# A change to a kernel

A Trainium2 kernel in raw Bass for eight cores. Each change is traced through the code before it is run; then its result is given, and at the end why.

## The inputs

From the reference program:

~~~python
D_MODEL = 1024
BATCH = 1
SEQ = 2048
DEPTH = 1
CHUNK = 64
Q_BLOCK = 128
D_MIX = D_MODEL
SB_HEAD_DIM = 64
SB_HEADS = (D_MIX // 2) // SB_HEAD_DIM
SB_W = SB_HEADS * SB_HEAD_DIM
MLA_V_DIM = 64
MLA_HEADS = (D_MIX - SB_W) // MLA_V_DIM
MLA_W = MLA_HEADS * MLA_V_DIM
MLA_NOPE_DIM = 64
MLA_ROPE_DIM = 32
MLA_QK_DIM = MLA_NOPE_DIM + MLA_ROPE_DIM
MLA_Q_RANK = (3 * D_MODEL) // 8
MLA_KV_RANK = D_MODEL // 4
ROPE_BASE = 10000.0
IN_SPLITS = (SB_W, SB_W, SB_W, MLA_Q_RANK, MLA_KV_RANK, MLA_ROPE_DIM)
D_IN = sum(IN_SPLITS)
D_FF = 4 * D_MODEL
LN_EPS = 1e-5
RMS_EPS = 1e-6
DEEPNORM_ALPHA = (2.0 * DEPTH) ** 0.25
DEEPNORM_BETA = (8.0 * DEPTH) ** -0.25
N_MOD = 6
kernel_name = "hybrid_sb_mla_deepnorm_adaln_block"
_drawn_inputs = setup_inputs
def setup_inputs(seed: int = 0) -> dict:
    key = jax.random.key(seed)
    ks = jax.random.split(key, 24)
    f32 = jnp.float32
    nrm = lambda k, shape, s: jax.random.normal(k, shape, f32) * s
    L, D = DEPTH, D_MODEL
    x = jax.random.normal(ks[0], (BATCH, SEQ, D), f32)
    c = jax.random.normal(ks[1], (BATCH, D), f32)
    ln_in_g = 1.0 + nrm(ks[2], (D,), 0.02)
    ln_in_b = nrm(ks[3], (D,), 0.02)
    w_ada = nrm(ks[4], (L, D, N_MOD * D), 0.1 * D ** -0.5)
    b_ada = nrm(ks[5], (L, N_MOD * D), 0.02)
    w_in_qk = nrm(ks[6], (L, D, 2 * SB_W), D ** -0.5)
    w_in_v = nrm(ks[7], (L, D, SB_W), D ** -0.5) * DEEPNORM_BETA
    w_in_lat = nrm(ks[8], (L, D, MLA_Q_RANK + MLA_KV_RANK + MLA_ROPE_DIM), D ** -0.5)
    w_in = jnp.concatenate([w_in_qk, w_in_v, w_in_lat], axis=-1)
    q_norm_g = 1.0 + nrm(ks[9], (L, MLA_Q_RANK), 0.02)
    kv_norm_g = 1.0 + nrm(ks[10], (L, MLA_KV_RANK), 0.02)
    w_uq = nrm(ks[11], (L, MLA_Q_RANK, MLA_HEADS * MLA_QK_DIM), MLA_Q_RANK ** -0.5)
    w_uk = nrm(ks[12], (L, MLA_KV_RANK, MLA_HEADS * MLA_NOPE_DIM), MLA_KV_RANK ** -0.5)
    w_uv = nrm(ks[13], (L, MLA_KV_RANK, MLA_HEADS * MLA_V_DIM), MLA_KV_RANK ** -0.5) * DEEPNORM_BETA
    w_ukv = jnp.concatenate([w_uk, w_uv], axis=-1)
    w_o = nrm(ks[14], (L, D_MIX, D), D_MIX ** -0.5) * DEEPNORM_BETA
    ln1_g = 1.0 + nrm(ks[15], (L, D), 0.02)
    ln1_b = nrm(ks[16], (L, D), 0.02)
    w_up = nrm(ks[17], (L, D, D_FF), D ** -0.5)
    w_down = nrm(ks[18], (L, D_FF, D), D_FF ** -0.5) * DEEPNORM_BETA
    ln2_g = 1.0 + nrm(ks[19], (L, D), 0.02)
    ln2_b = nrm(ks[20], (L, D), 0.02)
    return {"x": x, "c": c, "ln_in_g": ln_in_g, "ln_in_b": ln_in_b,
            "w_ada": w_ada, "b_ada": b_ada, "w_in": w_in,
            "q_norm_g": q_norm_g, "kv_norm_g": kv_norm_g, "w_uq": w_uq, "w_ukv": w_ukv,
            "w_o": w_o, "ln1_g": ln1_g, "ln1_b": ln1_b,
            "w_up": w_up, "w_down": w_down, "ln2_g": ln2_g, "ln2_b": ln2_b}
def setup_inputs(seed=0):
    import zlib
    import numpy as np
    out = dict(_drawn_inputs(seed))
    spreads = {}
    factors = {'ln_in_b': 2.769,
     'q_norm_g': 8.0,
     'kv_norm_g': 8.0,
     'w_uq': 3.2,
     'ln1_g': 2.744,
     'ln1_b': 2.737,
     'ln2_g': 2.84,
     'ln2_b': 2.95}
    for name, (base, spread) in spreads.items():
        noise = np.random.default_rng([zlib.crc32(name.encode()), seed]).standard_normal(out[name].shape)
        drawn = base * np.exp(spread * noise) if base else spread * noise
        out[name] = __import__('jax').numpy.asarray(drawn.astype(out[name].dtype))
    for name, factor in factors.items():
        out[name] = (out[name] * factor).astype(out[name].dtype)
    return out
~~~

## The kernel

This version passes the check below. Parts that the changes do not touch are left out, as marked.

~~~python
from contextlib import ExitStack
import numpy as np
import concourse.bass as bass
from concourse import mybir
ALU = mybir.AluOpType
ACT = mybir.ActivationFunctionType
AX = mybir.AxisListType
F32 = mybir.dt.float32
F32R = mybir.dt.float32r
CORES = 8
P = 128
SEQ = 2048
OWN = SEQ // CORES
D = 1024
KD = D // P
TG = 512
NG = SEQ // TG
TILES = SEQ // P
OT = OWN // P
HEADS = 8
HD = 64
ROPE = 32
QK = HD + ROPE
SBW = HEADS * HD
Q_RANK = 384
KV_RANK = 256
KQ = Q_RANK // P
KV = KV_RANK // P
LATW = KV_RANK + 2 * ROPE
# ... lines 30 to 37 left out
C_AT, LNG_AT, LNB_AT, LN1G_AT, LN1B_AT, ADA_AT, KVG_AT, QG_AT = 0, 8, 16, 24, 32, 40, 88, 90
CONST_COLS = 93
SHIFT1, SCALE1, GATE1, SHIFT2, SCALE2, GATE2 = range(6)
class Chain:
    def __init__(self, eng, sem):
        self.eng, self.sem, self.n = eng, sem, 0
    def step(self, instruction):
        self.n += 1
        instruction.then_inc(self.sem, 1)
        self.eng.wait_ge(self.sem, self.n)
class Scope:
# ... lines 49 to 57 left out
    def sb(self, name, shape, dtype=F32):
        return self.ctx.enter_context(self.nc.sbuf_tensor(f"{self.phase}_{name}", shape, dtype))
    def psum(self, name, shape):
        return self.ctx.enter_context(self.nc.psum_tensor(f"{self.phase}_{name}", shape, F32))
    def sem(self, name):
        self.sems.append(self.nc.alloc_semaphore(f"{self.phase}_{name}"))
        return self.sems[-1]
    def block(self):
        return self.ctx.enter_context(self.nc.Block())
def at_least(eng, sem, count):
    if count > 0:
        eng.wait_ge(sem, count)
def products(pe, out, wh, wl, xh, xl, first, last):
    pe.matmul(out, wh, xh, start=first, stop=False)
    pe.matmul(out, wl, xh, start=False, stop=False)
    return pe.matmul(out, wh, xl, start=False, stop=last)
def layer_norm_moments(nc, own, x, stats, moments):
    nc.vector.bn_stats(stats[:, 0, :], x[:, 0:512])
    own.step(nc.vector.bn_stats(stats[:, 1, :], x[:, 512:1024]))
    own.step(nc.vector.bn_aggr(moments, stats[:, :, :].rearrange("p a b -> p (a b)")))
def refine_rsqrt(nc, own, rstd, var, root, tmp):
    own.step(nc.vector.reciprocal(rstd, root))
    own.step(nc.vector.tensor_tensor(tmp, rstd, rstd, ALU.mult))
    own.step(nc.vector.scalar_tensor_tensor(out=tmp, in0=tmp, scalar=-0.5, in1=var, op0=ALU.mult, op1=ALU.mult))
    own.step(nc.vector.scalar_tensor_tensor(out=rstd, in0=tmp, scalar=1.5, in1=rstd, op0=ALU.add, op1=ALU.mult))
# ... lines 83 to 129 stand in the diff
            nc.scalar.activation(c_sig[:, :], cols[:, C_AT:C_AT + KD], ACT.Sigmoid).then_inc(c_sigmoid, 1)
            act.wait_ge(var_made, 1)
            nc.scalar.activation(root[:, :], var[:, :], ACT.Sqrt).then_inc(root_made, 1)
# ... lines 133 to 194 stand in the diff
    half, g = i // NG, NG - 1 - i % NG
    source = W["k"][4 * half:4 * half + 4, :, g * TG:(g + 1) * TG].rearrange("h p t -> p h t")
    eng.dma_start(stick_keys(R, i).bitcast(F32), source).then_inc(R["k_loaded"][i % 2], 16)
def phase_keys(nc, T, W, R, A):
    BANKS = 5
    JOBS = 20
    LAT, SBK, SBV, LATE = 0, 4, 8, 12
    OWN_G, OQ, OLAT, OPAIR, OROT, OWN_JOBS = NG, 0, 4, 6, 10, 12
# ... lines 203 to 217 stand in the diff
        lat_h, lat_l = (s.sb(n, [P, KV, TG], F32R) for n in ("lat_h", "lat_l"))
        keys = s.sb("keys", [P, 2, 2, TG], F32R)
        vals = s.sb("vals", [P, 2, HEADS, 2 * HD], F32R)
        rot = s.sb("rot", [3 * ROPE, TG], F32R)
        table = s.sb("table", [P, 4, 2 * ROPE])
        table_own = s.sb("table_own", [P, 2, OWN])
# ... lines 224 to 239 stand in the diff
        keys_stored = [s.sem(f"keys_stored{i}") for i in range(2)]
        vals_stored = [s.sem(f"vals_stored{i}") for i in range(2)]
        rot_stored = s.sem("rot_stored")
        dve_own = s.sem("dve_own")
        block = s.block()
        cols = R["cols"]
        FIRST = 4 + 4 + 2
        ADA = 4 * KD
# ... lines 248 to 270 left out
        def weight_raw(i):
            piece = raw[:, piece_of(i) % SLOTS, :]
            whole = 8 <= i < FIRST or i >= OWN_U
            return piece if whole else piece.rearrange("p (k n) -> p k n", k=KD)
# ... lines 275 to 320 left out
        def _(sp):
# ... lines 322 to 365 left out
            for g in range(NG):
# ... lines 367 to 376 left out
                last = g == NG - 1
# ... lines 378 to 416 left out
        def _(act):
            def weight_high(i):
                n = piece_of(i)
                act.wait_ge(raw_loaded[n % SLOTS], 16 * (n // SLOTS + 1))
                if OWN_Q <= i < OWN_C:
                    act.wait_ge(job_done, (NG - 1) * JOBS + SBV)
                elif OWN_C <= i < OWN_U:
                    act.wait_ge(job_done, (NG - 1) * JOBS + LATE)
                elif i >= OWN_U:
                    act.wait_ge(job_done, OWN_G * JOBS + OLAT)
                nc.scalar.activation(weight_target(i, True), weight_raw(i), ACT.Copy).then_inc(w_high, 1)
            def slice_high(g, k):
                act.wait_ge(turn_read, turn(g, k) + 1)
                if g and k == 0:
                    act.wait_ge(job_done, (g - 1) * JOBS + LATE)
                if g and k == KD:
                    act.wait_ge(job_done, g * JOBS)
                nc.scalar.activation(high_of(g, k), h_f[:, read(g, k) % F_RING, 0:columns_of(g)], ACT.Copy).then_inc(turn_high, 1)
            def rotary_high(g):
                u = turn(g, KD + KV)
                act.wait_ge(turned, u + 1)
# ... lines 438 to 440 left out
                nc.scalar.activation(rot[0:ROPE, :], flat, ACT.Copy).then_inc(turn_high, 1)
            def key_high(g, j):
                q = pair_slot(g, j)
                act.wait_ge(job_done, g * JOBS + j + 1)
                at_least(act, keys_stored[q % 2], 16 * (q // 2))
                nc.scalar.activation(keys[0:HD, q % 2, 0, :], ps[0:HD, j % BANKS, :], ACT.Copy)
                nc.scalar.activation(keys[HD:P, q % 2, 1, :], ps[HD:P, j % BANKS, :], ACT.Copy).then_inc(job_high, 1)
            def value_high(g, j):
                r = value_slot(g, j)
                act.wait_ge(job_done, g * JOBS + j + 1)
                at_least(act, vals_stored[r % 2], 16 * (r // 2))
                nc.scalar.activation(vals[:, r % 2, :, 0:HD], ps[:, j % BANKS, :].rearrange("p (h n) -> p h n", h=HEADS), ACT.Copy).then_inc(job_high, 1)
            def query_high(j):
                q = pair_slot(OWN_G, j)
                act.wait_ge(job_done, OWN_G * JOBS + j + 1)
                if j < OLAT:
                    act.wait_ge(keys_stored[q % 2], 16 * (q // 2))
                to = queries_at(j)
                for half in range(2):
                    rows = slice(half * HD, (half + 1) * HD)
                    other = slice((1 - half) * HD, (2 - half) * HD)
                    nc.scalar.activation(to[other, half, 0:OWN], ps[rows, j % BANKS, 0:OWN], ACT.Copy)
                    out = nc.scalar.activation(to[rows, half, 0:OWN], ps[rows, j % BANKS, 0:OWN], ACT.Copy)
                out.then_inc(job_high, 1)
            def squares(g, j, t, width):
# ... lines 466 to 486 stand in the diff
                    if j == SBV:
                        slice_high(g, KD)
                        slice_high(g, KD + 1)
                    value_high(g, j)
                    if j == SBV + 1:
                        rotary_high(g)
                    if g == NG - 1:
                        weight_high(OWN_Q + j - SBV)
# ... lines 495 to 515 left out
            for j in range(OROT, OWN_JOBS):
                r = value_slot(OWN_G, j)
                act.wait_ge(rot_made, j - OROT + 1)
                act.wait_ge(vals_stored[r % 2], 16 * (r // 2))
                nc.scalar.activation(vals[:, r % 2, 0:2, :].rearrange("p a b -> p (a b)"), junk[:, 0:OWN], ACT.Copy).then_inc(job_high, 1)
        @block.gpsimd
        def _(pool):
            def weight_low(i):
                pool.wait_ge(w_high, i + 1)
                nc.gpsimd.tensor_tensor(weight_target(i, False), weight_raw(i), weight_target(i, True).bitcast(F32), ALU.subtract).then_inc(w_low, 1)
# ... lines 526 to 533 stand in the diff
            for g in range(NG):
                slice_low(g, KD)
                slice_low(g, KD + 1)
                if g == NG - 1:
                    for i in range(OWN_Q, OWN_C):
                        weight_low(i)
                for k in range(KD):
                    slice_low(g + 1, k)
# ... lines 542 to 548 left out
        def _(dve):
            own = Chain(dve, dve_own)
            def slice_read(g, k):
                u, v = turn(g, k), read(g, k)
                dve.wait_ge(turned, u + 1)
                at_least(dve, turn_low, v - F_RING + 1)
                to = h_f[:, v % F_RING, 0:columns_of(g)]
                source = ps_t[:, u % 2, :, :].rearrange("p a b -> p (a b)")[:, 0:columns_of(g)]
                if k < KD:
                    step = nc.vector.tensor_scalar(to, source, R["g1"][:, k:k + 1], R["b1"][:, k:k + 1], ALU.mult, ALU.add)
                else:
                    gain = (QG_AT if g == OWN_G else KVG_AT) + k - KD
                    step = nc.vector.tensor_scalar(to, source, cols[:, gain:gain + 1], None, ALU.mult)
                step.then_inc(turn_read, 1)
            def rotary_low(g):
                u = turn(g, KD + KV)
                dve.wait_ge(turn_high, u + 1)
                nc.vector.tensor_tensor(rot[ROPE:2 * ROPE, :], ps_t[0:ROPE, u % 2, :, :].rearrange("p a b -> p (a b)"), rot[0:ROPE, :].bitcast(F32), ALU.subtract).then_inc(turn_read, 1)
            def latent_scale(g, width):
                own.step(nc.vector.tensor_scalar(lvar[:, :], ssq[:, :], 1.0 / width, RMS_EPS, ALU.mult, ALU.add))
                dve.sem_inc(lvar_made, 1)
                dve.wait_ge(lroot_made, g + 1)
                refine_rsqrt(nc, own, lrstd[:, :], lvar[:, :], lroot[:, :], tmp[:, :])
            def normalise_latents(g):
# ... lines 573 to 578 left out
                dve.sem_inc(latn_made, 1)
            def key_low(g, j):
                q = pair_slot(g, j)
                dve.wait_ge(job_high, g * JOBS + j + 1)
                nc.vector.tensor_tensor(keys[HD:P, q % 2, 0, :], ps[0:HD, j % BANKS, :], keys[0:HD, q % 2, 0, :].bitcast(F32), ALU.subtract)
                nc.vector.tensor_tensor(keys[0:HD, q % 2, 1, :], ps[HD:P, j % BANKS, :], keys[HD:P, q % 2, 1, :].bitcast(F32), ALU.subtract).then_inc(job_low, 1)
            def value_low(g, j):
                r = value_slot(g, j)
                dve.wait_ge(job_high, g * JOBS + j + 1)
                nc.vector.tensor_tensor(vals[:, r % 2, :, HD:2 * HD], ps[:, j % BANKS, :].rearrange("p (h n) -> p h n", h=HEADS), vals[:, r % 2, :, 0:HD].bitcast(F32), ALU.subtract).then_inc(job_low, 1)
            def query_low(j):
                to = queries_at(j)
                dve.wait_ge(job_high, OWN_G * JOBS + j + 1)
                for half in range(2):
                    rows = slice(half * HD, (half + 1) * HD)
# ... lines 594 to 597 left out
                out.then_inc(job_low, 1)
            def modulate(g, k):
                n = FIRST + g * KD + k
                dve.wait_ge(raw_loaded[n % SLOTS], 16 * (n // SLOTS + 1))
                if k == 0:
                    at_least(dve, mod_summed, g)
                    step = nc.vector.tensor_scalar(partial[:, :], raw[:, n % SLOTS, :], R["c_act"][:, 0:1], None, ALU.mult)
                else:
                    dve.wait_ge(ada_used, g * KD + k)
                    step = nc.vector.scalar_tensor_tensor(out=partial[:, :], in0=raw[:, n % SLOTS, :], scalar=R["c_act"][:, k:k + 1], in1=partial[:, :], op0=ALU.mult, op1=ALU.add)
                step.then_inc(ada_used, 1)
# ... lines 609 to 619 stand in the diff
                    dve.wait_ge(job_high, g * JOBS + LAT + t + 1)
# ... lines 621 to 626 stand in the diff
                    key_low(g, j)
                    for k in (j - SBK,) if g < NG - 1 else range(2 * (j - SBK), 2 * (j - SBK) + 2):
                        modulate(g, k)
                    t = j - SBK
                    if t < tiles:
                        dve.wait_ge(x_loaded[t], 16 * (g + 1))
                        layer_norm_moments(nc, own, x[:, t, :], stats, moments[:, t, :])
                own.step(nc.vector.tensor_scalar(var[:, :], moments[:, :, 1], LN_EPS, None, ALU.add))
                dve.sem_inc(var_made, 1)
                for j in range(SBV, LATE):
# ... lines 637 to 640 left out
                    if j == SBV + 1:
                        rotary_low(g)
                        dve.wait_ge(root_made, g + 1)
# ... lines 644 to 646 left out
                    if SBV < j < SBV + 3:
                        for t in (2 * (j - SBV) - 2, 2 * (j - SBV) - 1):
                            if t < tiles:
                                nc.vector.tensor_scalar(x[:, t, :], x[:, t, :], moments[:, t, 0:1], rstd[:, t:t + 1], ALU.subtract, ALU.mult).then_inc(xhat_made, 1)
# ... lines 651 to 653 left out
                dve.wait_ge(mod_summed, g + 1)
                m = 2 + g
                nc.vector.scalar_tensor_tensor(out=R["mod"][:, m, :], in0=ps_col[:, 0:KD], scalar=0.0 if m == SHIFT2 else 1.0, in1=cols[:, ADA_AT + m * KD:ADA_AT + (m + 1) * KD], op0=ALU.add, op1=ALU.add).then_inc(mod_taken, 1)
            dve.wait_ge(mod_taken, NG)
# ... lines 658 to 662 left out
            for t in range(OT):
                dve.wait_ge(job_high, OWN_G * JOBS + OLAT + t + 1)
# ... lines 665 to 673 left out
            dve.wait_ge(turn_low, read(OWN_G, KD + KQ))
            for j in range(OPAIR, OROT):
                query_low(j)
            for j in range(OROT, OWN_JOBS):
                r = value_slot(OWN_G, j)
                first, second = h_f[:, 0, 0:OWN], h_f[:, 1, 0:OWN]
                dve.wait_ge(job_done, OWN_G * JOBS + j + 1)
# ... lines 681 to 683 left out
                dve.sem_inc(rot_made, 1)
                dve.wait_ge(job_high, OWN_G * JOBS + j + 1)
                nc.vector.tensor_tensor(vals[:, r % 2, 2:4, :].rearrange("p a b -> p (a b)"), junk[:, 0:OWN], vals[:, r % 2, 0:2, :].rearrange("p a b -> p (a b)").bitcast(F32), ALU.subtract).then_inc(job_low, 1)
        @block.tensor
        def _(pe):
# ... lines 689 to 691 left out
            def turn_slice(g, k):
                at_least(pe, xhat_made, 4 * g if g < OWN_G else 4 * (NG - 1) + OT)
                to = turn_place(turn(g, k))
                for t in range(columns_of(g) // P):
                    mm = pe.transpose(to[:, t, :], x[:, t, k * P:(k + 1) * P], R["ident"][:, :])
                mm.then_inc(turned, 1)
            def turn_latents(g):
                pe.wait_ge(latn_made, g + 1)
                for k in range(KV):
                    to = turn_place(turn(g, KD + k))
                    for t in range(4):
                        mm = pe.transpose(to[:, t, :], lat[:, t, k * P:(k + 1) * P], R["ident"][:, :])
                    mm.then_inc(turned, 1)
            def turn_rotary(g):
                to = turn_place(turn(g, KD + KV))
                for t in range(4):
                    mm = pe.transpose(to[0:ROPE, t, :], lat[:, t, KV_RANK:KV_RANK + ROPE], R["ident"][:, :])
                mm.then_inc(turned, 1)
# ... lines 710 to 719 stand in the diff
                        if t == 0:
                            pe.wait_ge(turn_low, read(g, k) + 1)
                        mm = products(pe, out, h_h[:, k, rows], h_l[:, k, rows], wl_h[:, k, :], wl_l[:, k, :], k == 0, k == KD - 1)
                    mm.then_inc(job_done, 1)
                for m in range(4):
                    cs = slice(m * P, (m + 1) * P)
                    if g == 0:
                        pe.wait_ge(w_low, m + 1)
# ... lines 728 to 730 left out
                    mm.then_inc(job_done, 1)
                for t in range(4):
                    rows = slice(t * P, (t + 1) * P)
                    if g == 0:
                        pe.wait_ge(w_low, 8)
# ... lines 736 to 738 left out
                    mm.then_inc(job_done, 1)
# ... lines 740 to 743 left out
                if g == 0:
                    pe.wait_ge(w_low, FIRST)
                pe.wait_ge(turn_low, read(g, READS))
                for j in range(LATE, JOBS):
                    turn_slice(g + 1, j - LATE)
                    out = open_job(g, j)
                    for k in range(KV):
# ... lines 751 to 753 left out
                        else:
                            rows = slice(late(j) * P, (late(j) + 1) * P)
                            mm = products(pe, out, lat_h[:, k, rows], lat_l[:, k, rows], wu_h[:, k, SBW:2 * SBW], wu_l[:, k, SBW:2 * SBW], k == 0, k == KV - 1)
                    mm.then_inc(job_done, 1)
# ... lines 758 to 772 left out
            for t in range(OT):
                rows = slice(t * P, (t + 1) * P)
# ... lines 775 to 779 left out
            for k in range(KQ):
                to = turn_place(turn(OWN_G, KD + k))
# ... lines 782 to 798 left out
def phase_stick_breaking(nc, T, W, R, L, F):
# ... lines 800 to 806 left out
    with Scope(nc, "s") as s:
# ... lines 808 to 810 left out
        incl, rest, ident = (s.sb(n, [P, P], F32R) for n in ("incl", "rest", "ident"))
        zeros = s.sb("zeros", [P, TG], F32R)
# ... lines 813 to 828 left out
        const_loaded, const_made, zeros_made = s.sem("const_loaded"), s.sem("const_made"), s.sem("zeros_made")
# ... lines 830 to 851 left out
        def _(sp):
# ... lines 853 to 866 left out
            for i in range(3, 2 * NG):
                load_keys(i)
                load_values(i - 1)
                if i == 3:
                    sp.dma_start(L["krot"][0:3 * ROPE, :].bitcast(F32), W["rot"]).then_inc(l_loaded, 16)
                    for part in range(3):
                        rows = W["qr"][part // 2].rearrange("(h p) q -> p h q", p=ROPE)
# ... lines 874 to 918 left out
        def _(dve):
            dve.wait_ge(table_loaded, 32)
            for h in range(HEADS):
                step = nc.vector.tensor_copy(L["mq_r"][3 * ROPE:P, h, :], mask_q)
            step.then_inc(table_made, 1)
            dve.wait_ge(table_made, 2)
            for k in range(N + VALUES + 1):
# ... lines 926 to 947 left out
                if pair is not None:
                    dve.wait_ge(y_low_made, pair + 1)
                    first = pair % 2 * 2
                    for parity in range(2):
                        to = R["y"][parity * HD:(parity + 1) * HD, pair, :]
# ... lines 953 to 967 left out
        def _(pe):
# ... lines 969 to 982 left out
            def sums(n, triangle, done):
# ... lines 984 to 1031 left out
def phase_latent_attention(nc, W, R, L):
# ... lines 1033 to 1039 left out
    PER_HEAD = 6
# ... lines 1041 to 1045 left out
    with Scope(nc, "m") as s:
# ... lines 1047 to 1049 left out
        zeros = s.sb("zeros", [P, P], F32R)
        th = s.sb("th", [P, 2, TILES, OWN], F32R)
        tl = [R["hq"][:, :, :].rearrange("p a (b n) -> p (a b) n", b=2), s.sb("tl", [P, TILES, OWN], F32R)]
# ... lines 1053 to 1055 left out
        sums = s.sb("sums", [P, 2, 2, 4])
# ... lines 1057 to 1062 left out
        ps_t = s.psum("ps_t", [P, 2, 4, P])
# ... lines 1064 to 1068 left out
        turned, high_made, low_made = s.sem("turned"), s.sem("high_made"), s.sem("low_made")
# ... lines 1070 to 1122 left out
        def _(dve):
# ... lines 1124 to 1127 left out
            for k in range(END):
# ... lines 1129 to 1141 left out
                        out = nc.vector.tensor_scalar(diagonal[:, tile, :], R["ident"][:, :], inverse[:, tile:tile + 1], None, ALU.mult)
# ... lines 1143 to 1154 left out
                if late == 0 and 0 <= h < HEADS:
                    dve.wait_ge(y_low_made, h + 1)
                    own.step(nc.vector.tensor_tensor(y_sum[:, :], ps_y[0:HD, 0:OWN], y_low[:, :], ALU.add))
                    to = R["y"][(h % 2) * HD:(h % 2 + 1) * HD, 4 + h // 2, :]
                    nc.vector.tensor_tensor(to, ps_y[0:HD, OWN:2 * OWN], y_sum[:, :], ALU.mult).then_inc(y_made, 1)
        @block.tensor
        def _(pe):
            pe.wait_ge(zeros_made, 1)
            for k in range(END):
# ... lines 1164 to 1183 left out
                for at, (steps, blocks) in VALUES_AT.items():
# ... lines 1185 to 1187 left out
                    first, last = steps == 3, steps == PER_HEAD
# ... lines 1189 to 1202 left out
                            mm = pe.matmul(ps_y[0:HD, OWN + tile * P:OWN + (tile + 1) * P], R["ones"][:, 0:HD], diagonal[:, tile, :], start=True, stop=True)
# ... lines 1204 to 1206 left out
def phase_finish(nc, T, W, R, F, out):
    SLOTS = 2
# ... lines 1209 to 1211 left out
    F_RING = 3
    LAST = 3
    with Scope(nc, "f") as s:
# ... lines 1215 to 1219 left out
        rows = s.sb("rows", [P, 4, D])
        y_h, y_l = R["hq"][:, :, 0:OWN], R["hq"][:, :, OWN:2 * OWN]
        z = s.sb("z", [P, OT, D])
        h_h, h_l = (part[:, 0:KD * OWN].rearrange("p (k n) -> p k n", k=KD) for part in R["wk"])
        h_f = s.sb("h_f", [P, F_RING, OWN])
# ... lines 1225 to 1227 left out
        stats = s.sb("stats", [P, 2, 6])
        moments = s.sb("moments", [P, OT, 2])
        var, root, rstd, tmp = (s.sb(n, [P, OT]) for n in ("var", "root", "rstd", "tmp"))
        ps_d = s.psum("ps_d", [P, OT, D])
        ps_u = s.psum("ps_u", [P, 2, TG])
        ps_t = s.psum("ps_t", [P, 2, TG])
# ... lines 1234 to 1243 left out
        var_made, root_made, xhat_made = s.sem("var_made"), s.sem("root_made"), s.sem("xhat_made")
        turned, turn_high, turn_read, turn_low = (s.sem(n) for n in ("turned", "turn_high", "turn_read", "turn_low"))
# ... lines 1246 to 1417 left out
        def _(pe):
            for g, (gate, bank) in enumerate(((GATE1, ps_t), (GATE2, ps_u))):
                for k in range(KD):
                    column = R["mod"][:, gate, k:k + 1].to_broadcast([P, P])
# ... lines 1422 to 1443 left out
            pe.wait_ge(xhat_made, OT)
            for k in range(KD):
# ... lines 1446 to 1448 left out
                mm.then_inc(turned, 1)
            def up(f):
# ... lines 1451 to 1453 left out
                for k in range(KD):
                    if f == 0:
                        pe.wait_ge(turn_low, k + 1)
# ... lines 1457 to 1470 left out
                    for t in range(OT):
                        mm = down(f - 1, t)
                    mm.then_inc(down_done, 1)
            for t in range(OT):
                for f in range(FB - LAST, FB):
                    mm = down(f, t)
                mm.then_inc(tile_done, 1)
def build_program():
# ... lines 1479 to 1485 stand in the diff
        "chunk_of_key": (ROPE, SEQ), "sb_const": (P, 3 * P + 16),
    }
    T = {name: nc.dram_tensor(name, shape, F32, kind="ExternalInput").ap() for name, shape in shapes.items()}
    out = nc.dram_tensor("out", (OWN, D), F32, kind="ExternalOutput").ap()
    W = {
        "k": nc.dram_tensor("k_scratch", (2 * HEADS, P, SEQ), F32).ap(),
        "v": nc.dram_tensor("v_scratch", (2, SEQ, HEADS * P), F32).ap(),
        "q": nc.dram_tensor("q_scratch", (2 * HEADS, P, 2 * OWN), F32).ap(),
        "qr": nc.dram_tensor("qr_scratch", (2, HEADS * ROPE, OWN), F32).ap(),
        "xo": nc.dram_tensor("xo_scratch", (OWN, D), F32).ap(),
        "rot": nc.dram_tensor("rot_scratch", (3 * ROPE, SEQ), F32).ap(),
    }
    with Scope(nc, "r") as r:
        R = {
            "cols": r.sb("cols", [P, CONST_COLS]), "ident": r.sb("ident", [P, P]), "ones": r.sb("ones", [P, P]),
            "c_act": r.sb("c_act", [P, KD]), "mod": r.sb("mod", [P, 6, KD]),
            "g1": r.sb("g1", [P, KD]), "b1": r.sb("b1", [P, KD]), "g2": r.sb("g2", [P, KD]), "b2": r.sb("b2", [P, KD]),
        }
        R["wk"] = [r.sb(f"wk{i}", [P, KD * LATW], F32R) for i in range(2)]
        R["hq"] = r.sb("hq", [P, KD, TG], F32R)
        latent_weights = [part[:, :].rearrange("p (k n) -> p k n", k=KD) for part in R["wk"]]
        R["k_loaded"], R["q_loaded"] = [r.sem(f"k_loaded{i}") for i in range(2)], r.sem("q_loaded")
        stored = r.sem("stored")
        with Scope(nc, "a") as a:
# ... lines 1510 to 1515 stand in the diff
        F = {"stored": stored, "down_raw": r.sb("down_raw", [P, 2, 2, D])}
        with Scope(nc, "l") as l:
            L = {"kv": l.sb("kv", [P, 2, SEQ], F32R), "mq": l.sb("mq", [P, HEADS, 2 * OWN], F32R), "mq_r": l.sb("mq_r", [P, HEADS, OWN], F32R), "krot": l.sb("krot", [P, SEQ], F32R)}
            phase_stick_breaking(nc, T, W, R, L, F)
            phase_latent_attention(nc, W, R, L)
        phase_finish(nc, T, W, R, F, out)
    return nc
# ... lines 1523 to 1526 left out
    return np.concatenate([cos, cos], axis=1), np.concatenate([-sin, sin], axis=1)
# ... lines 1528 to 1533 left out
    own = np.stack([np.tile(cos[tokens].T, (4, 1)), np.tile(sin[tokens].T, (4, 1))], axis=1)
# ... lines 1535 to 1539 left out
    sb = np.concatenate([p[:, None] >= p[None, :], p[:, None] < p[None, :], np.eye(P), strict], axis=1)
    made = {"rope_keys": keys, "rope_own": own, "mask_own": mask_own, "chunk_of_key": chunk_of_key, "sb_const": sb, "ident": np.eye(P)}
    return {name: np.ascontiguousarray(a.astype(np.float32)) for name, a in made.items()}
def kernel(x, c, ln_in_g, ln_in_b, w_ada, b_ada, w_in, q_norm_g, kv_norm_g, w_uq, w_ukv, w_o, ln1_g, ln1_b, w_up, w_down, ln2_g, ln2_b):
    from concourse.bass_utils import run_bass_kernel_spmd
    x0 = np.ascontiguousarray(x[0])
    w = np.ascontiguousarray(w_in[0])
    at = 3 * SBW + Q_RANK
    rot = at + KV_RANK
    half = ROPE // 2
    w_lat = np.concatenate([w[:, at:rot + ROPE], w[:, rot + half:rot + ROPE], w[:, rot:rot + half]], axis=1)
    uq = np.asarray(w_uq[0]).reshape(Q_RANK, HEADS, QK)
    swapped = np.concatenate([uq[:, :, HD + half:], uq[:, :, HD:HD + half]], axis=2)
# ... lines 1553 to 1560 stand in the diff
    shared = {name: np.ascontiguousarray(a) for name, a in shared.items()}
    inputs = []
    for core in range(CORES):
        mine = dict(shared)
        mine["x_own"] = np.ascontiguousarray(x0[core::CORES])
        mine.update(core_constants(core))
        inputs.append(mine)
    done = run_bass_kernel_spmd(build_program(), inputs, core_ids=list(range(CORES)))
    y = np.stack([done.results[core]["out"] for core in range(CORES)], axis=1)
    return y.reshape(1, SEQ, D)
~~~

## The check

Each version is built for the chip and then run in the instruction-level simulator with its race detector on. The run must end, and the outputs must be finite and agree with the reference within bounds. A version can fail by a data race, a semaphore race, a deadlock, NaN or inf, wrong values, a read of memory that it has not written, or a refusal by the build. The simulator fills memory that was never written with NaN and refuses most reads of bytes that still belong to an earlier tile.

## Change 1, to the kernel above

~~~diff
--- before.py
+++ after.py
@@ -83,47 +83,52 @@
 def key_columns(T, i):
     return T["w_in"].rearrange("(k p) n -> p k n", p=P)[:, :, SBW + i * P:SBW + (i + 1) * P]
 def phase_begin(nc, T, R, A):
-    SLOTS = 8
-    PER_MOD = SLOTS // 2
-    DIRECT = 2
+    ROWS = KD
+    SUMMED = 5
+    AHEAD = 2
+    F_RING = A["h_f"].shape[1]
     with Scope(nc, "b") as s:
-        raw = s.sb("raw", [P, SLOTS, 2, D])
+        ada = s.sb("ada", [P, KD, ROWS, 2, P])
         lat_raw = s.sb("lat_raw", [P, KD, LATW])
-        partial = s.sb("partial", [P, 2, D])
+        partial = s.sb("partial", [P, 2, 2, P])
         zeros = s.sb("zeros", [P, P])
         c_sig = s.sb("c_sig", [P, KD])
         c_act = R["c_act"]
         stats = s.sb("stats", [P, 2, 6])
         moments = s.sb("moments", [P, 4, 2])
         var, root, rstd, tmp = (s.sb(n, [P, 4]) for n in ("var", "root", "rstd", "tmp"))
-        ps_col = s.psum("ps_col", [P, 512])
+        gain0, bias0, shift = (s.sb(n, [P, KD]) for n in ("gain0", "bias0", "shift"))
+        x, h_f, h_h, h_l = A["x"], A["h_f"], A["h_h"], R["hq"]
+        ps, ps_t, ps_col = A["ps"], A["ps_t"], A["ps_col"]
         const_loaded = s.sem("const_loaded")
         x_loaded = [s.sem(f"x_loaded{t}") for t in range(4)]
-        raw_loaded = [s.sem(f"raw_loaded{i}") for i in range(SLOTS)]
+        ada_loaded = [s.sem(f"ada_loaded{j}") for j in range(KD)]
         lat_loaded = [s.sem(f"lat_loaded{m}") for m in range(2)]
         c_sigmoid, c_made, ones_set = s.sem("c_sigmoid"), s.sem("c_made"), s.sem("ones_set")
-        var_made, root_made = s.sem("var_made"), s.sem("root_made")
+        var_made, root_made, xhat_made = s.sem("var_made"), s.sem("root_made"), s.sem("xhat_made")
         partial_made, mod_summed = s.sem("partial_made"), s.sem("mod_summed")
         lat_high, lat_low = s.sem("lat_high"), s.sem("lat_low")
         dve_own = s.sem("dve_own")
+        turned, turn_read, turn_high, turn_low = (A[n] for n in ("turned", "turn_read", "turn_high", "turn_low"))
+        raw, raw_loaded, w_high, w_low = A["raw"], A["raw_loaded"], A["w_high"], A["w_low"]
         block = s.block()
         cols = R["cols"]
         def lat_rows(m):
             return slice(m * (KD // 2), (m + 1) * (KD // 2))
+        def weight_raw(i):
+            return raw[:, i, :].rearrange("p (k n) -> p k n", k=KD)
         @block.sync
         def _(sp):
             sp.dma_start(cols[:, :], T["cols"]).then_inc(const_loaded, 16)
             sp.dma_start(R["ident"][:, :], T["ident"]).then_inc(const_loaded, 16)
             for t in range(4):
-                sp.dma_start(A["x"][:, t, :], T["x"][t * P:(t + 1) * P, :]).then_inc(x_loaded[t], 16)
-            for n in range(SLOTS):
-                m, k = n // 4, n % 4 * 2
-                rows = T["w_ada"].rearrange("(p k) n -> p k n", k=KD)[:, k:k + 2, m * D:(m + 1) * D]
-                sp.dma_start(raw[:, n, :, :], rows).then_inc(raw_loaded[n], 16)
+                sp.dma_start(x[:, t, :], T["x"][t * P:(t + 1) * P, :]).then_inc(x_loaded[t], 16)
             for m in range(2):
                 sp.dma_start(lat_raw[:, lat_rows(m), :], T["w_lat"].rearrange("(k p) n -> p k n", p=P)[:, lat_rows(m), :]).then_inc(lat_loaded[m], 16)
-            for i, loaded in enumerate(A["raw_loaded"]):
-                sp.dma_start(A["raw"][:, i, :].rearrange("p (k n) -> p k n", k=KD), key_columns(T, i)).then_inc(loaded, 16)
+            for j in range(KD):
+                sp.dma_start(ada[:, j, :, :, :].rearrange("p r m f -> p (r m f)"), T["ada_first"][j]).then_inc(ada_loaded[j], 16)
+            for i, loaded in enumerate(raw_loaded):
+                sp.dma_start(weight_raw(i), key_columns(T, i)).then_inc(loaded, 16)
         @block.scalar
         def _(act):
             act.wait_ge(const_loaded, 32)
@@ -133,62 +138,105 @@
             for m in range(2):
                 act.wait_ge(lat_loaded[m], 16)
                 nc.scalar.activation(A["wl_h"][:, lat_rows(m), :], lat_raw[:, lat_rows(m), :], ACT.Copy).then_inc(lat_high, 1)
+            def weight_high(i):
+                act.wait_ge(raw_loaded[i], 16)
+                nc.scalar.activation(A["wk_h"][:, :, i * P:(i + 1) * P], weight_raw(i), ACT.Copy).then_inc(w_high, 1)
+            for k in range(KD):
+                act.wait_ge(turn_read, k + 1)
+                nc.scalar.activation(h_h[:, k, :], h_f[:, k % F_RING, :], ACT.Copy).then_inc(turn_high, 1)
+                if k >= KD - 2:
+                    weight_high(k - KD + 2)
         @block.gpsimd
         def _(pool):
             nc.gpsimd.memset(R["ones"][:, :], 1.0)
             nc.gpsimd.memset(zeros[:, :], 0.0).then_inc(ones_set, 1)
-            pool.wait_ge(lat_high, 1)
-            nc.gpsimd.tensor_tensor(A["wl_l"][:, lat_rows(0), :], lat_raw[:, lat_rows(0), :], A["wl_h"][:, lat_rows(0), :].bitcast(F32), ALU.subtract).then_inc(lat_low, 1)
+            for m in range(2):
+                pool.wait_ge(lat_high, m + 1)
+                nc.gpsimd.tensor_tensor(A["wl_l"][:, lat_rows(m), :], lat_raw[:, lat_rows(m), :], A["wl_h"][:, lat_rows(m), :].bitcast(F32), ALU.subtract).then_inc(lat_low, 1)
+            for k in range(KD):
+                pool.wait_ge(turn_high, k + 1)
+                nc.gpsimd.tensor_tensor(h_l[:, k, :], h_f[:, k % F_RING, :], h_h[:, k, :].bitcast(F32), ALU.subtract).then_inc(turn_low, 1)
         @block.vector
         def _(dve):
             own = Chain(dve, dve_own)
             dve.wait_ge(const_loaded, 32)
             dve.wait_ge(c_sigmoid, 1)
             nc.vector.tensor_tensor(c_act[:, :], cols[:, C_AT:C_AT + KD], c_sig[:, :], ALU.mult).then_inc(c_made, 1)
+            scale_bias, shift_bias = cols[:, ADA_AT + KD:ADA_AT + 2 * KD], cols[:, ADA_AT:ADA_AT + KD]
+            own.step(nc.vector.tensor_scalar(shift[:, :], scale_bias, 1.0, None, ALU.add))
+            nc.vector.tensor_tensor(gain0[:, :], shift[:, :], cols[:, LNG_AT:LNG_AT + KD], ALU.mult)
+            own.step(nc.vector.tensor_tensor(bias0[:, :], shift[:, :], cols[:, LNB_AT:LNB_AT + KD], ALU.mult))
+            own.step(nc.vector.tensor_tensor(bias0[:, :], bias0[:, :], shift_bias, ALU.add))
             for t in range(4):
                 dve.wait_ge(x_loaded[t], 16)
-                layer_norm_moments(nc, own, A["x"][:, t, :], stats, moments[:, t, :])
+                layer_norm_moments(nc, own, x[:, t, :], stats, moments[:, t, :])
             nc.vector.tensor_scalar(var[:, :], moments[:, :, 1], LN_EPS, None, ALU.add).then_inc(var_made, 1)
+            def sum_rows(j):
+                dve.wait_ge(ada_loaded[j], 16)
+                to = partial[:, j % 2, :, :]
+                own.step(nc.vector.tensor_scalar(to, ada[:, j, 0, :, :], c_act[:, 0:1], None, ALU.mult))
+                for r in range(1, SUMMED):
+                    step = nc.vector.scalar_tensor_tensor(out=to, in0=ada[:, j, r, :, :], scalar=c_act[:, r:r + 1], in1=to, op0=ALU.mult, op1=ALU.add)
+                    if r + 1 < SUMMED:
+                        own.step(step)
+                step.then_inc(partial_made, 1)
+            def modulation(j):
+                dve.wait_ge(mod_summed, j + 1)
+                shift_sum, scale_sum = ps_col[:, j:j + 1], ps_col[:, KD + j:KD + j + 1]
+                nc.vector.tensor_scalar(R["g1"][:, j:j + 1], scale_sum, cols[:, LNG_AT + j:LNG_AT + j + 1], gain0[:, j:j + 1], ALU.mult, ALU.add)
+                own.step(nc.vector.tensor_tensor(shift[:, j:j + 1], shift_sum, bias0[:, j:j + 1], ALU.add))
+                own.step(nc.vector.scalar_tensor_tensor(out=R["b1"][:, j:j + 1], in0=scale_sum, scalar=cols[:, LNB_AT + j:LNB_AT + j + 1], in1=shift[:, j:j + 1], op0=ALU.mult, op1=ALU.add))
             dve.wait_ge(var_made, 1)
             dve.wait_ge(root_made, 1)
             refine_rsqrt(nc, own, rstd[:, :], var[:, :], root[:, :], tmp[:, :])
             for t in range(4):
-                nc.vector.tensor_scalar(A["x"][:, t, :], A["x"][:, t, :], moments[:, t, 0:1], rstd[:, t:t + 1], ALU.subtract, ALU.mult)
-            for n in range(DIRECT, SLOTS):
-                m, k = n // PER_MOD, n % PER_MOD * 2
-                dve.wait_ge(raw_loaded[n], 16)
-                for b in range(2):
-                    if b == 0 and n in (DIRECT, PER_MOD):
-                        own.step(nc.vector.tensor_scalar(partial[:, m, :], raw[:, n, 0, :], c_act[:, k:k + 1], None, ALU.mult))
-                    else:
-                        own.step(nc.vector.scalar_tensor_tensor(out=partial[:, m, :], in0=raw[:, n, b, :], scalar=c_act[:, k + b:k + b + 1], in1=partial[:, m, :], op0=ALU.mult, op1=ALU.add))
-                if n % PER_MOD == PER_MOD - 1:
-                    dve.sem_inc(partial_made, 1)
-            dve.wait_ge(mod_summed, 1)
-            nc.vector.tensor_tensor(R["mod"][:, SHIFT1, :], ps_col[:, 0:KD], cols[:, ADA_AT:ADA_AT + KD], ALU.add)
-            own.step(nc.vector.scalar_tensor_tensor(out=R["mod"][:, SCALE1, :], in0=ps_col[:, KD:2 * KD], scalar=1.0, in1=cols[:, ADA_AT + KD:ADA_AT + 2 * KD], op0=ALU.add, op1=ALU.add))
-            nc.vector.tensor_tensor(R["g1"][:, :], R["mod"][:, SCALE1, :], cols[:, LNG_AT:LNG_AT + KD], ALU.mult)
-            own.step(nc.vector.tensor_tensor(R["b1"][:, :], R["mod"][:, SCALE1, :], cols[:, LNB_AT:LNB_AT + KD], ALU.mult))
-            own.step(nc.vector.tensor_tensor(R["b1"][:, :], R["b1"][:, :], R["mod"][:, SHIFT1, :], ALU.add))
-            dve.wait_ge(lat_high, 2)
-            nc.vector.tensor_tensor(A["wl_l"][:, lat_rows(1), :], lat_raw[:, lat_rows(1), :], A["wl_h"][:, lat_rows(1), :].bitcast(F32), ALU.subtract).then_inc(lat_low, 1)
+                nc.vector.tensor_scalar(x[:, t, :], x[:, t, :], moments[:, t, 0:1], rstd[:, t:t + 1], ALU.subtract, ALU.mult).then_inc(xhat_made, 1)
+            sum_rows(0)
+            for k in range(KD):
+                if k + 1 < KD:
+                    sum_rows(k + 1)
+                modulation(k)
+                dve.wait_ge(turned, k + 1)
+                at_least(dve, turn_low, k - F_RING + 1)
+                nc.vector.tensor_scalar(h_f[:, k % F_RING, :], ps_t[:, k % 2, :, :].rearrange("p a b -> p (a b)"), R["g1"][:, k:k + 1], R["b1"][:, k:k + 1], ALU.mult, ALU.add).then_inc(turn_read, 1)
+            for i in range(2):
+                dve.wait_ge(w_high, i + 1)
+                nc.vector.tensor_tensor(A["wk_l"][:, :, i * P:(i + 1) * P], weight_raw(i), A["wk_h"][:, :, i * P:(i + 1) * P].bitcast(F32), ALU.subtract).then_inc(w_low, 1)
         @block.tensor
         def _(pe):
             pe.wait_ge(ones_set, 1)
             pe.matmul(ps_col[:, 0:2 * KD], zeros[:, :], zeros[:, 0:2 * KD], start=True, stop=False, skip_group_check=True)
-            def add(m, features, column, last):
-                for j in range(KD):
-                    mm = pe.matmul(ps_col[:, m * KD + j:m * KD + j + 1], features[:, j * P:(j + 1) * P], column, start=False, stop=last, skip_group_check=True)
-                return mm
+            def add(j, m, features, column, last):
+                return pe.matmul(ps_col[:, m * KD + j:m * KD + j + 1], features, column, start=False, stop=last, skip_group_check=True)
+            def latents(k):
+                pe.wait_ge(turn_low, k + 1)
+                if k == 0:
+                    pe.wait_ge(lat_low, 2)
+                for t in range(4):
+                    rows = slice(t * P, (t + 1) * P)
+                    mm = products(pe, ps[:, t, 0:LATW], h_h[:, k, rows], h_l[:, k, rows], A["wl_h"][:, k, :], A["wl_l"][:, k, :], k == 0, k == KD - 1)
+                    if k == KD - 1:
+                        mm.then_inc(A["job_done"], 1)
+            pe.wait_ge(const_loaded, 32)
+            pe.wait_ge(xhat_made, 4)
             pe.wait_ge(c_made, 1)
-            for n in range(DIRECT):
-                pe.wait_ge(raw_loaded[n], 16)
-                for b in range(2):
-                    add(0, raw[:, n, b, :], R["c_act"][:, 2 * n + b:2 * n + b + 1], False)
-            for m in range(2):
-                pe.wait_ge(partial_made, m + 1)
-                mm = add(m, partial[:, m, :], R["ones"][:, 0:1], True)
-            mm.then_inc(mod_summed, 1)
+            for j in range(KD):
+                at_least(pe, turn_read, j - 1)
+                for t in range(4):
+                    mm = pe.transpose(ps_t[:, j % 2, t, :], x[:, t, j * P:(j + 1) * P], R["ident"][:, :])
+                mm.then_inc(turned, 1)
+                pe.wait_ge(ada_loaded[j], 16)
+                for r in range(SUMMED, ROWS):
+                    for m in range(2):
+                        add(j, m, ada[:, j, r, m, :], c_act[:, r:r + 1], False)
+                if j >= AHEAD:
+                    latents(j - AHEAD)
+                pe.wait_ge(partial_made, j + 1)
+                for m in range(2):
+                    mm = add(j, m, partial[:, j % 2, m, :], R["ones"][:, 0:1], True)
+                mm.then_inc(mod_summed, 1)
+            for k in range(KD - AHEAD, KD):
+                latents(k)
 def stick_keys(R, i):
     return R["wk"][i % 2][:, 0:SEQ].rearrange("p (h t) -> p h t", h=4)
 def load_stick_keys(eng, W, R, i):
@@ -203,15 +251,15 @@
     TURNS = KD + KV + 1
     READS = KD + KV
     SLOTS = 2
-    F_RING = 3
+    F_RING = A["h_f"].shape[1]
     with Scope(nc, "k") as s:
         x = A["x"]
         wl_h, wl_l = A["wl_h"], A["wl_l"]
-        wk_h, wk_l, wv_h, wv_l = (s.sb(n, [P, KD, SBW], F32R) for n in ("wk_h", "wk_l", "wv_h", "wv_l"))
+        wk_h, wk_l = A["wk_h"], A["wk_l"]
+        wv_h, wv_l = (s.sb(n, [P, KD, SBW], F32R) for n in ("wv_h", "wv_l"))
         wu_h, wu_l = (s.sb(n, [P, KV, 2 * SBW], F32R) for n in ("wu_h", "wu_l"))
         partial = s.sb("partial", [P, D])
-        h_h, h_l = s.sb("h_h", [P, KD, TG], F32R), R["hq"]
-        h_f = s.sb("h_f", [P, F_RING, TG])
+        h_h, h_l, h_f = A["h_h"], R["hq"], A["h_f"]
         lat = s.sb("lat", [P, 4, LATW])
         own_lat = lat[:, :, :].rearrange("p a b -> p (a b)")
         junk = s.sb("junk", [P, Q_RANK])
@@ -224,16 +272,14 @@
         stats = s.sb("stats", [P, 2, 6])
         moments = s.sb("moments", [P, 4, 2])
         var, root, rstd, tmp, ssq, lvar, lroot, lrstd = (s.sb(n, [P, 4]) for n in ("var", "root", "rstd", "tmp", "ssq", "lvar", "lroot", "lrstd"))
-        ps = s.psum("ps", [P, BANKS, TG])
-        ps_t = s.psum("ps_t", [P, 2, 4, P])
-        ps_col = s.psum("ps_col", [P, 512])
+        ps, ps_t, ps_col = A["ps"], A["ps_t"], A["ps_col"]
         x_loaded = [s.sem(f"x_loaded{t}") for t in range(4)]
         raw, raw_loaded = A["raw"], A["raw_loaded"]
         table_loaded, own_loaded, x_stored = s.sem("table_loaded"), s.sem("own_loaded"), s.sem("x_stored")
-        w_high, w_low = s.sem("w_high"), s.sem("w_low")
+        w_high, w_low = A["w_high"], A["w_low"]
         ada_used, mod_summed, mod_taken = s.sem("ada_used"), s.sem("mod_summed"), s.sem("mod_taken")
-        turned, turn_read, turn_high, turn_low = (s.sem(n) for n in ("turned", "turn_read", "turn_high", "turn_low"))
-        job_done, job_high, job_low = s.sem("job_done"), s.sem("job_high"), s.sem("job_low")
+        turned, turn_read, turn_high, turn_low = (A[n] for n in ("turned", "turn_read", "turn_high", "turn_low"))
+        job_done, job_high, job_low = A["job_done"], s.sem("job_high"), s.sem("job_low")
         var_made, root_made, xhat_made = s.sem("var_made"), s.sem("root_made"), s.sem("xhat_made")
         lvar_made, lroot_made, latn_made = s.sem("lvar_made"), s.sem("lroot_made"), s.sem("latn_made")
         rot_made = s.sem("rot_made")
@@ -466,21 +512,17 @@
                 act.wait_ge(job_done, g * JOBS + j + 1)
                 at_least(act, job_high, g * JOBS + j)
                 nc.scalar.activation(junk[:, 0:width], ps[:, j % BANKS, 0:width], ACT.Square, accum_out=ssq[:, t:t + 1]).then_inc(job_high, 1)
-            for k in range(KD):
-                slice_high(0, k)
-                if k % 2 == 1:
-                    weight_high(k // 2)
             for g in range(NG):
                 for t in range(4):
                     squares(g, LAT + t, t, KV_RANK)
                     if g == 0:
-                        weight_high(4 + t)
+                        weight_high(2 + t)
                 act.wait_ge(lvar_made, g + 1)
                 nc.scalar.activation(lroot[:, :], lvar[:, :], ACT.Sqrt).then_inc(lroot_made, 1)
                 for j in range(SBK, SBV):
                     key_high(g, j)
-                    if g == 0 and j < SBK + 2:
-                        weight_high(8 + j - SBK)
+                    if g == 0:
+                        weight_high(6 + j - SBK)
                 act.wait_ge(var_made, g + 1)
                 nc.scalar.activation(root[:, :], var[:, :], ACT.Sqrt).then_inc(root_made, 1)
                 for j in range(SBV, LATE):
@@ -526,8 +568,6 @@
             def slice_low(g, k):
                 pool.wait_ge(turn_high, turn(g, k) + 1)
                 nc.gpsimd.tensor_tensor(low_of(g, k), h_f[:, read(g, k) % F_RING, 0:columns_of(g)], high_of(g, k).bitcast(F32), ALU.subtract).then_inc(turn_low, 1)
-            for k in range(KD):
-                slice_low(0, k)
             pool.wait_ge(w_low, 4)
             for i in range(4, FIRST):
                 weight_low(i)
@@ -609,11 +649,6 @@
             def weight_low(i):
                 dve.wait_ge(w_high, i + 1)
                 nc.vector.tensor_tensor(weight_target(i, False), weight_raw(i), weight_target(i, True).bitcast(F32), ALU.subtract).then_inc(w_low, 1)
-            for k in range(KD):
-                slice_read(0, k)
-                if k >= 3 and k % 2 == 1:
-                    weight_low(k // 2 - 1)
-            weight_low(3)
             for g in range(NG):
                 tiles = 4 if g + 1 < NG else OT
                 for t in range(4):
@@ -621,6 +656,8 @@
                     if t == 0:
                         at_least(dve, turned, turn(g, 0))
                     nc.vector.tensor_copy(lat[:, t, :], ps[:, (LAT + t) % BANKS, 0:LATW]).then_inc(job_low, 1)
+                    if g == 0 and t < 2:
+                        weight_low(2 + t)
                 dve.wait_ge(job_low, g * JOBS + SBK)
                 normalise_latents(g)
                 for j in range(SBK, SBV):
@@ -710,10 +747,8 @@
             def open_job(g, j):
                 at_least(pe, job_low, g * JOBS + j - BANKS + 1)
                 return ps[:, j % BANKS, :]
-            for k in range(KD):
-                turn_slice(0, k)
             for g in range(NG):
-                for t in range(4):
+                for t in range(4 if g else 0):
                     rows = slice(t * P, (t + 1) * P)
                     out = open_job(g, LAT + t)[:, 0:LATW]
                     for k in range(KD):
@@ -1479,7 +1514,7 @@
     nc = bass.Bass("TRN2", target_bir_lowering=False)
     shapes = {
         "x": (SEQ, D), "x_own": (OWN, D), "cols": (P, CONST_COLS), "ident": (P, P),
-        "w_ada": (D, 6 * D), "w_in": (D, 3 * SBW + Q_RANK + KV_RANK + ROPE), "w_lat": (D, LATW),
+        "w_ada": (D, 6 * D), "ada_first": (KD, P, 2 * D), "w_in": (D, 3 * SBW + Q_RANK + KV_RANK + ROPE), "w_lat": (D, LATW),
         "w_uq": (Q_RANK, 1024), "w_ukv": (KV_RANK, 2 * SBW), "w_o": (D, D), "w_up": (D, D_FF), "w_down": (D_FF, D),
         "ln_in_g": (1, D), "ln_in_b": (1, D), "ln1_g": (1, D), "ln1_b": (1, D), "ln2_g": (1, D), "ln2_b": (1, D),
         "rope_keys": (P, TILES, 2 * ROPE), "rope_own": (P, 2, OWN), "mask_own": (ROPE, OWN),
@@ -1510,6 +1545,11 @@
             A = {"x": a.sb("x", [P, 4, D]), "wl_h": latent_weights[0], "wl_l": latent_weights[1]}
             A["raw"] = a.sb("raw", [P, 2, D])
             A["raw_loaded"] = [a.sem(f"raw_loaded{i}") for i in range(2)]
+            A["wk_h"], A["wk_l"] = (a.sb(n, [P, KD, SBW], F32R) for n in ("wk_h", "wk_l"))
+            A["h_h"], A["h_f"] = a.sb("h_h", [P, KD, TG], F32R), a.sb("h_f", [P, 3, TG])
+            A["ps"], A["ps_t"], A["ps_col"] = a.psum("ps", [P, 5, TG]), a.psum("ps_t", [P, 2, 4, P]), a.psum("ps_col", [P, TG])
+            for name in ("turned", "turn_read", "turn_high", "turn_low", "w_high", "w_low", "job_done"):
+                A[name] = a.sem(name)
             phase_begin(nc, T, R, A)
             phase_keys(nc, T, W, R, A)
         R["y"] = r.sb("y", [P, KD, OWN])
@@ -1553,8 +1593,9 @@
     uq_laid = np.concatenate([uq[:, :, :HD].reshape(Q_RANK, -1), uq[:, :, HD:].reshape(Q_RANK, -1), swapped.reshape(Q_RANK, -1)], axis=1)
     cols = np.concatenate([c[0].reshape(P, KD), by_partition(ln_in_g), by_partition(ln_in_b), by_partition(ln1_g[0]), by_partition(ln1_b[0]),
                            by_partition(b_ada[0]), by_partition(kv_norm_g[0]), by_partition(q_norm_g[0])], axis=1)
+    ada_first = np.asarray(w_ada[0])[:, :2 * D].reshape(P, KD, 2, KD, P).transpose(3, 0, 1, 2, 4).reshape(KD, P, 2 * D)
     shared = {
-        "x": x0, "cols": cols, "w_ada": w_ada[0], "w_in": w, "w_lat": w_lat, "w_uq": uq_laid, "w_ukv": w_ukv[0], "w_o": w_o[0],
+        "x": x0, "cols": cols, "w_ada": w_ada[0], "ada_first": ada_first, "w_in": w, "w_lat": w_lat, "w_uq": uq_laid, "w_ukv": w_ukv[0], "w_o": w_o[0],
         "w_up": w_up[0], "w_down": w_down[0], "ln_in_g": ln_in_g.reshape(1, D), "ln_in_b": ln_in_b.reshape(1, D),
         "ln1_g": ln1_g, "ln1_b": ln1_b, "ln2_g": ln2_g, "ln2_b": ln2_b,
     }
~~~

### Trace

1. Hunks in order.
 - `phase_begin` buffers: `ada` [P,8,8,2,128], `partial` [P,2,2,P], `gain0`, `bias0`, `shift`. `ps_col`, `ps` and `ps_t` now come from `A`. New semaphores `ada_loaded[j]`, `xhat_made`; shared `turned`, `turn_*`, `w_*`, `job_done`.
 - sync: eight `ada_first` loads, then two key-weight loads.
 - scalar, gpsimd: slices of group 0 split into `h_h`/`h_l`; `weight_high(0)` and `(1)`; both halves of `wl_l` on gpsimd.
 - vector: `sum_rows`, `modulation`, `h_f` writes, low parts of weights 0 and 1.
 - tensor: per-column sums in `ps_col`, transposes into `ps_t`, latent products into `ps` banks 0 to 3.
 - `phase_keys`: group 0 prologue removed, weight order shifted, buffers and semaphores taken from `A`.
 - host: `ada_first`, its shape, the new allocations.

2. Host layout. `reshape(P, KD, 2, KD, P)` makes row p*8+r and column m*1024+j*128+f. `transpose(3, 0, 1, 2, 4)` gives (j,p,r,m,f), and one j holds 8*2*128 = 2048 elements per partition, equal to 2*D. `c[0].reshape(P, KD)` uses the same p*8+r. The sum lands at column m*8+j with f on partitions, as `by_partition` columns are used. The algebra: `g1` = scale_sum*g + (1+b_scale)*g, and `b1` = scale_sum*b + shift_sum + (1+b_scale)*b + b_shift. This is the intended affine.

3. Space. In bytes per partition: `ada` 65536, `lat_raw` 10240, `partial` 2048, `zeros` 512; `A` has 16384+8192+32768+16384+6144 = 79872; `R` has 20480+16384 plus about 2000. The total is near 197000, below about 208 KiB. PSUM: 5+2+1 = 8 banks, and both phases now take these from `A`. It fits.

4. `partial` ring. `sum_rows(j+1)` writes slot (j+1)%2, last read by the final adds of j-1. On the vector queue it comes after `modulation(j-1)`, which waited `mod_summed` >= j. For j=1 the slot is new; for j=7, `sum_rows(7)` follows `modulation(5)`, which waited 6. Ordered. `c_act` reaches the tensor engine through `c_made`.

5. `ps_t` and `h_f`. Iteration j waits `turn_read` >= j-1 before rewriting bank j%2: j=2 waits 1, the reading of slice 0; j=7 waits 6, slice 5. `h_f` slot k%3 waits `turn_low` >= k-2, the gpsimd read of slice k-3, which itself followed the scalar read. These close.

6. Latents. `latents(k)` waits `turn_low` >= k+1 and at k=0 `lat_low` >= 2. Four accumulation groups are open at once, but `ps[:, t, 0:LATW]` puts each in its own bank. `start` is k==0, `stop` k==7, and `job_done` reaches 4. `phase_keys` skips these four by `range(4 if g else 0)`. At iteration j=2 the wait is for slice 0, which needs only `mod_summed` 1, so there is no cycle.

7. Weights. `phase_begin` takes both `w_high` and `w_low` to 2. Scalar then does 2..5 beside `squares` and 6..9 beside `key_high`, ten in all. Vector does low 2 and 3, then gpsimd passes `pool.wait_ge(w_low, 4)` and does 4..9. The products need `w_low` m+1, 8, then 10; each producer stands before its need. The reload conditions in sync are left out; the increments match the former counts.

8. Has `g1` landed before the slice read takes it as a pointer scalar? Its write has no step of its own, but `shift` and `b1` follow it on the same queue, each with `own.step`. The Trainium skill's VectorE page says one intervening op removes the stale read of a statistic. The `own.step` waits on these two later instructions also cover `g1`'s earlier write, so this closes.

9. `ps_col` accumulation bits. One zero matmul with `start=True` covers columns 0 to 15 and sets their bits. All later adds use `start=False` and `skip_group_check=True`, so `stop=last` per column disturbs no other column. The sums are right if the accesses are kept apart.

10. Are they kept apart? `ps_col` is [P, 512] fp32, exactly one bank. After
 `mm = add(j, m, partial[:, j % 2, m, :], R["ones"][:, 0:1], True)` and `mm.then_inc(mod_summed, 1)`
 the vector engine may run `modulation(j)`, which reads `ps_col[:, j:j + 1]` and `ps_col[:, KD + j:KD + j + 1]` in three instructions. The tensor engine meanwhile enters j+1 and writes the same bank at column j+1. Formerly one `mod_summed` followed all sums.

11. Could a wait in iteration j+1 hold the tensor engine? Take j=0. After `mod_summed` = 1, iteration 1 meets `at_least(pe, turn_read, 0)`, which emits nothing, then transposes into `ps_t`, then `ada_loaded[1]` (a DMA), then `add(1, m, ada[:, 1, r, m, :], ...)` for r = 5,6,7: six writes to the bank. Nothing there waits on `modulation(0)`.
 Middle, j=3: iteration 4 waits `turn_read` >= 3, which shows slice 2 read and so `modulation(2)` done, not `modulation(3)`. `latents(2)` comes after the adds and shows only slice 2.
 Last, j=6: iteration 7 waits `turn_read` >= 6, slice 5, while `modulation(6)` is open.

12. The second write set is no better placed. The final adds of j+1 wait `partial_made` >= j+2, incremented by the last instruction of `sum_rows(j+1)`. On the vector queue `modulation(j)` stands directly after it. A tensor engine waiting there is released just as those reads begin. If the tensor engine is instead the late one, the reads start at `mod_summed` and only four transposes separate them from the direct adds, with no semaphore.

13. Do disjoint columns save it? The Trainium skill's PSUM page says a TensorE write and a VectorE read in one bank and quadrant collide even at disjoint columns, that hardware does not arbitrate, and that PSUM must be guarded by bank and quadrant. Both accesses span all 128 partitions, so all four quadrants are shared. The bank conflict stands.

14. Remaining places. `ps` after the barrier is read by `squares` and then `tensor_copy` behind `job_high`. The printed `phase_keys` code writes `R["mod"]` rows 2+g, and finish uses `GATE1` and `GATE2`; no printed line reads the dropped rows 0 and 1. No other fault appears.

15. Values, space and waits hold together. The weak place is `ps_col`: from column 1 on, writes for column j+1 are unordered with the vector reads of column j in the same bank. The forecast is a data race by PSUM bank conflict; the remaining doubt is whether the accesses overlap, if only overlap is reported.

Verdict before the run: it fails with a data race (chance of passing: 24 in 100).

### Result

The version failed with a data race.

~~~text
PsumBankConflict: PSUM bank conflict (core 0): DVE READ(a_ps_col) and the earlier PE WRITE(a_ps_col) both use PSUM bank 7, partitions 0-31, and nothing orders them: the earlier instruction is PE instruction #23 and engine DVE is only synchronized with PE instructions through #13.
Prior Instruction I-353 :  PE Matmult out=[dt.float32@a_ps_col_set+9:[[512, 128], [1, 1]]] in=[dt.float32@r_c_act_set+7:[[8, 128], [1, 1]], dt.float32@b_ada_set+3968:[[16384, 128], [1, 128]]] start_tensor_calc=False stop_tensor_calc=False tile_size=(128, 128) tile_position=(0, 0) 
Current Instruction I-190 : DVE TensorScalarPtr out=[dt.float32@r_g1_set:[[8, 128], [1, 1]]] in=[dt.float32@a_ps_col_set+8:[[512, 128], [1, 1]], dt.float32@r_cols_set+8:[[93, 128], [1, 1]], dt.float32@b_gain0_set:[[8, 128], [1, 1]]] op0=AluOpType.mult reverse0=False op1=AluOpType.add reverse1=False apply_transpose=False is_tensor_scalar_addr=False is_scalar_tensor_tensor=False is_tensor_tensor_scan=False negate_second_output=False 
~~~

## Trying a fix

Steps 10 and 11 found this fault. PE #23 is the r=7 add of j=1 into column 9; DVE's I-190 reads column 8 in `modulation(0)`, synchronized only through #13. The adds of j need `turn_read` >= j, whose increment follows `modulation(j - 1)` on DVE.

~~~diff
--- before.py
+++ after.py
@@ -226,4 +226,5 @@
                     mm = pe.transpose(ps_t[:, j % 2, t, :], x[:, t, j * P:(j + 1) * P], R["ident"][:, :])
                 mm.then_inc(turned, 1)
+                at_least(pe, turn_read, j)
                 pe.wait_ge(ada_loaded[j], 16)
                 for r in range(SUMMED, ROWS):
~~~

The read of slice j-1 follows all `ps_col` reads of `modulation(j - 1)`, so both add sets of column j now come after them. The risk is a cycle: slice j-1 needs `turned` >= j, `mod_summed` >= j and an older `turn_low`, all produced before or independently of this wait, and `sum_rows(j)` precedes `modulation(j - 1)`. No buffer or count is added. A second fault in the left-out reload waits of `phase_keys` stays possible. Chance of passing: 85 in 100.

The patched version deadlocked.

~~~text
DeadlockException: Deadlock detected!
simulate(): machine quiescent with 5 timeline(s) still parked — deadlock:
  Core 0: SP waits for PL, PL waits for ACT, ACT waits for SP.
  Core 0: SP is stuck at I-613 (EventSemaphore, just before kernel.py:382): a_w_low (Sem111) is 8 and must be >= 9. PL I-1401 (TensorTensor, kernel.py:568) would add 1, but comes 1 instruction after I-1400, where PL is stuck; 11 more instructions would add to it.
  Core 0: PL is stuck at I-1400 (EventSemaphore, just before kernel.py:568): a_w_high (Sem110) is 8 and must be >= 9. ACT I-929 (Activation, kernel.py:474) would add 1, but comes 4 instructions after I-925, where ACT is stuck; 11 more instructions would add to it.
[cut]
~~~

### A second try, on top of the first

The bank conflict no longer appears; a second fault in change 1 now shows. ACT has made weights 0 to 7. Counting back four instructions from I-929, `weight_high(8)`, gives I-925: the `keys_stored` wait of `key_high(0, SBK + 2)`, whose slot is likely reused from pair 0. SP, likely before issuing that store, waits `a_w_low` >= 9 for a raw-slot reload; Pool adds it only after `w_high` >= 9. Change 1 set this off by moving weight 8 from `SBK` to `SBK + 2`, and weight 9 from `SBK + 1` to `SBK + 3`. The message is cut after PL. Weights 8 and 9 must stand before the third key pair. Two conversions after each of the first two pairs supply that, in order 6 to 9, keeping the shortened prologue.

~~~diff
--- before.py
+++ after.py
@@ -523,6 +523,7 @@
                 for j in range(SBK, SBV):
                     key_high(g, j)
-                    if g == 0:
-                        weight_high(6 + j - SBK)
+                    if g == 0 and j < SBK + 2:
+                        weight_high(6 + 2 * (j - SBK))
+                        weight_high(7 + 2 * (j - SBK))
                 act.wait_ge(var_made, g + 1)
                 nc.scalar.activation(root[:, :], var[:, :], ACT.Sqrt).then_inc(root_made, 1)
~~~

Weights 8 and 9 now need only the first two key jobs, both free of stores, so Pool can bring `w_low` to 10 while SP waits. DVE may stand at `modulate(0, 0)` meanwhile; job `SBK + 1` needs `job_low` >= 1, already given. The total stays ten conversions in ascending order. The remaining risk is another wait in the left-out SP code, or a race that the deadlock hid. Chance of passing: 82 in 100.

The patched version passed the check.

The patched version passed, so the added `turn_read` wait and the moved conversions together suffice; the chip was not tried. The patch cures both faults. The first wait also takes in slice j-1's read, more than the `ps_col` reads alone need, and gives up overlapping column j's adds with `modulation(j - 1)`; weights 6 to 9 lose their one-per-pair spread. The order of reload and store in SP was a guess at left-out lines; the pass fits it.

## Why change 1 failed

The rule is the message's, and the Trainium skill's PSUM page states it too: guard by bank and quadrant, since disjoint columns still collide. Before the change a single `mod_summed`, raised after all sums, kept DVE's reads behind every write of the bank. A chip would be harmed when the accesses overlap: the page gives wrong read data and `PSUM_COLLISION`.

The deadlock has its own rule: where one in-order queue both reloads a ring and stores results, the work that frees a ring slot must not stand behind a wait for a store that the queue issues after the reload. Before the change, weights 8 and 9 followed the first two key pairs and so met no such wait.

The trace in hindsight. The forecast was right about the race. Steps 10 to 13 decided it: they name the bank, the missing wait and the six adds of iteration 1, one of which is the reported write. The doubt in step 15, whether only an overlap is reported, is settled: the message objects that nothing orders the pair.

Step 7 missed the deadlock that the race hid. It sets the sync reload conditions aside as left out, yet says that each producer stands before its need; for SP's wait on the low part of weight 8 that is false, as the run of the first patch showed. So are the sentence in step 14 that no other fault appears and the one in step 15 that the waits hold together.

To carry over. When a sum finished once is split so that a reader takes column j while TensorE goes on to column j+1, check whether both columns share a PSUM bank and quadrant, and look for the wait that holds the next write until the read is done. When conversions that free a ring slot move later in a queue, check also which waits they now stand behind, and whether the engine that reloads the ring must first satisfy them.
